# A change to a kernel

A Trainium2 kernel in Tile for eight cores. Each change is traced through the code before it is run; then its result is given, and at the end why.

## The inputs

From the reference program:

~~~python
D_MODEL = 1024
BATCH = 1
SEQ = 512
DEPTH = 1
CHUNK = 64
HG_HEADS = 4
HG_DK = 128
HG_DV = 128
HG_KWIDTH = HG_HEADS * HG_DK
HG_VWIDTH = HG_HEADS * HG_DV
GDN_HEADS = 4
GDN_DK = 128
GDN_DV = 128
GDN_QK = GDN_HEADS * GDN_DK
GDN_V = GDN_HEADS * GDN_DV
CONV_K = 4
PEER_HEADS = 8
PEER_DKEY = 256
PEER_NKEYS = 128
PEER_TOPK = 16
PEER_EXPERTS = PEER_NKEYS * PEER_NKEYS
PEER_BLOCK = 128
EPS = 1e-6
IN_SIZES = (HG_KWIDTH, HG_KWIDTH, HG_VWIDTH, HG_VWIDTH, 2 * GDN_QK + GDN_V, GDN_V, GDN_HEADS, GDN_HEADS, D_MODEL, D_MODEL)
IN_COLS = sum(IN_SIZES)
kernel_name = "hybrid_hgrn2_gdn_peer_adaln"
_drawn_inputs = setup_float32
def setup_float32(seed: int = 0) -> dict:
    key = jax.random.key(0)
    ks = jax.random.split(key, 24)
    f32 = jnp.float32
    nrm = lambda k, shp, s: (jax.random.normal(k, shp, f32) * s)
    dt = jnp.exp(jax.random.uniform(ks[10], (DEPTH, GDN_HEADS), f32, minval=math.log(1e-3), maxval=math.log(1e-1)))
    return {
        'x': nrm(ks[0], (BATCH, SEQ, D_MODEL), 1.0),
        'c': nrm(ks[1], (BATCH, D_MODEL), 1.0),
        'ada_w': nrm(ks[2], (DEPTH, D_MODEL, 6 * D_MODEL), 0.5 * D_MODEL ** -0.5),
        'ada_b': nrm(ks[3], (DEPTH, 6 * D_MODEL), 0.01),
        'norm1_g': 1.0 + nrm(ks[4], (DEPTH, D_MODEL), 0.02),
        'norm2_g': 1.0 + nrm(ks[5], (DEPTH, D_MODEL), 0.02),
        'final_g': 1.0 + nrm(ks[6], (D_MODEL,), 0.02),
        'w_in': nrm(ks[7], (DEPTH, D_MODEL, IN_COLS), D_MODEL ** -0.5),
        'hg_lb_logits': nrm(ks[8], (DEPTH, HG_KWIDTH), 0.5),
        'hg_norm_g': 1.0 + nrm(ks[9], (DEPTH, HG_DV), 0.02),
        'gdn_conv_w': nrm(ks[11], (DEPTH, CONV_K, 2 * GDN_QK + GDN_V), CONV_K ** -0.5),
        'gdn_a_log': jnp.log(jax.random.uniform(ks[12], (DEPTH, GDN_HEADS), f32, minval=1.0, maxval=16.0)),
        'gdn_dt_bias': dt + jnp.log(-jnp.expm1(-dt)),
        'gdn_norm_g': 1.0 + nrm(ks[13], (DEPTH, GDN_DV), 0.02),
        'w_branch_hg': nrm(ks[14], (DEPTH, HG_VWIDTH, D_MODEL), HG_VWIDTH ** -0.5),
        'w_branch_gdn': nrm(ks[15], (DEPTH, GDN_V, D_MODEL), GDN_V ** -0.5),
        'w_out': nrm(ks[16], (DEPTH, D_MODEL, D_MODEL), D_MODEL ** -0.5),
        'peer_wq': nrm(ks[17], (DEPTH, D_MODEL, PEER_HEADS * PEER_DKEY), D_MODEL ** -0.5),
        'peer_subkeys': nrm(ks[18], (DEPTH, PEER_HEADS, 2, PEER_NKEYS, PEER_DKEY // 2), (PEER_DKEY // 2) ** -0.5),
        'peer_u': nrm(ks[19], (DEPTH, PEER_EXPERTS, D_MODEL), D_MODEL ** -0.5),
        'peer_v': nrm(ks[20], (DEPTH, PEER_EXPERTS, D_MODEL), PEER_HEADS ** -0.5),
    }
def setup_float32(seed=0):
    import zlib
    import numpy as np
    out = dict(_drawn_inputs(seed))
    spreads = {}
    factors = {'ada_b': 5.902,
     'norm1_g': 8.0,
     'norm2_g': 53.84,
     'final_g': 7.588,
     'hg_norm_g': 26.225,
     'gdn_a_log': 3.219,
     'gdn_norm_g': 32.762}
    for name, (base, spread) in spreads.items():
        noise = np.random.default_rng([zlib.crc32(name.encode()), seed]).standard_normal(out[name].shape)
        drawn = base * np.exp(spread * noise) if base else spread * noise
        out[name] = __import__('jax').numpy.asarray(drawn.astype(out[name].dtype))
    for name, factor in factors.items():
        out[name] = (out[name] * factor).astype(out[name].dtype)
    return out
def setup_inputs():
    return {k: jnp.asarray(v).astype(jnp.bfloat16) for k, v in setup_float32(0).items()}
~~~

## The kernel

This version passes the check below. Parts that the changes do not touch are left out, as marked.

~~~python
from concourse import mybir
import concourse.bass as bass
import numpy as np
F16 = mybir.dt.float16
F32 = mybir.dt.float32
BF = mybir.dt.bfloat16
I32 = mybir.dt.int32
A = mybir.AluOpType
AF = mybir.ActivationFunctionType
AX = mybir.AxisListType.X
G8 = [list(range(8))]
W8 = ("core_a", "core_b", "hbm")
EPS = 1e-6
def input_shard_spec():
    return {
        "ada_w": (None, W8, None),
        "c": (None, W8),
        "peer_wq": (None, None, W8),
        "peer_subkeys": (None, W8, None, None, None),
        "peer_u": (None, W8, None),
        "peer_v": (None, W8, None),
        "gdn_a_log": (None, ("core_a", "core_b")),
        "gdn_dt_bias": (None, ("core_a", "core_b")),
    }
# ... lines 25 to 43 left out
def kernel(tc, ins, outs):
    nc = tc.nc
    gp = nc.gpsimd
    class Ordered:
        def __init__(self, eng):
            self.eng = eng
        def __getattr__(self, name):
            f = getattr(self.eng, name)
            def call(*a, **k):
                r = f(*a, **k)
                if r is not None and hasattr(r, "ins"):
                    tc.keep_in_program_order(r)
                return r
            return call
    v, sc, pe, sy = Ordered(nc.vector), Ordered(nc.scalar), Ordered(nc.tensor), Ordered(nc.sync)
    ident_np, pack_np, dyn_np = _const_tables()
    identD = nc.inline_tensor(ident_np)
    packD = nc.inline_tensor(pack_np)
    dynD = nc.inline_tensor(dyn_np)
    w_in = ins["w_in"]
    def coll(out, inn, **kw):
        with tc.collective(replica_groups=G8, shared_outs=[out], sems=1) as cc:
            inc = cc.remote_dma_broadcast_einops(out, inn, remote_sem=cc.sems[0], **kw)
            cc.wait_inc(cc.sems[0], inc, acquire=[out])
    def mm(out, lhsT, rhs, start=True, stop=True):
        pe.matmul(out, lhsT=lhsT, rhs=rhs, start=start, stop=stop)
    def tt(e, out, a, b, op=A.mult):
        e.tensor_tensor(out=out, in0=a, in1=b, op=op)
    with tc.sbuf_pool(name="per", bufs=1) as per:
        ppc = tc.tile_pool(name="ps", bufs=5, space=bass.MemoryType.PSUM)
        pp = ppc.__enter__()
        plc = tc.tile_pool(name="lg", bufs=3, space=bass.MemoryType.PSUM)
        plp = plc.__enter__()
        def ps(name, shape=(128, 512), dt=F32):
            return pp.tile(list(shape), dt, name=name, tag="ps")
        def pslong(name, shape=(128, 512), dt=F32):
            return plp.tile(list(shape), dt, name=name, tag="lg")
# ... lines 81 to 83 left out
        slot = (nc.tensor.partition_id() // 2) * 2
        ident = per.tile([128, 128], F16, name="ident")
        identb = per.tile([128, 128], BF, name="identb")
        identf = per.tile([128, 64], F32, name="identf")
        pack = per.tile([128, 128 + 128 + 192 + 7 * 128], F16, name="pack")
        dyn = per.tile([128, 8], F32, name="dyn")
# ... lines 90 to 93 left out
        onesb = per.tile([128, 128], BF, name="onesb")
        mh = per.tile([128, 4], F32, name="mh")
        cA = per.tile([128, 68], F32, name="cA")
        cB = per.tile([128, 18], F32, name="cB")
        mods = per.tile([128, 48], F32, name="mods")
        a2 = per.tile([128, 8], F32, name="a2")
        UT = per.tile([128, 8, 2048], BF, name="UT")
        wq = per.tile([128, 8, 256], BF, name="wq")
        skT = per.tile([128, 2, 128], BF, name="skT")
        x1T = per.tile([128, 8, 64], F32, name="x1T")
        h2T = per.tile([128, 2, 8, 32], F16, name="h2T")
        H2 = per.tile([128, 2, 8, 8, 32], F16, name="H2")
        v.memset(onesb[:], 1.0)
        ph = per.tile([128, 2], F32, name="ph")
        def rstd(pool, name, p, n, scale, eps, parts=128):
            t = pool.tile([parts, n], F32, name=name + "s")
            v.tensor_scalar(out=t[:], in0=p, scalar1=scale, scalar2=eps, op0=A.mult, op1=A.add)
            r = pool.tile([parts, n], F32, name=name + "r")
            tt(gp, r[:], t[:], mh[0:parts, 0:n], A.pow)
            return r
# ... lines 114 to 117 left out
        ada = pa.tile([128, 6144], BF, name="ada")
        cc_t = pa.tile([128, 1], BF, name="cc_t")
        vecA = pa.tile([68, 128], BF, name="vecA")
        vecB = pa.tile([18, 128], BF, name="vecB")
        xt = pa.tile([128, 2, 1024], BF, name="xt")
        xh = pa.tile([3, 1024], BF, name="xh")
        xo = pa2.tile([64, 1024], BF, name="xo")
        Wh = pa.tile([128, 8, 8, 128], BF, name="Wh")
        Wab = pa.tile([128, 8, 8], BF, name="Wab")
        Wg = pa.tile([128, 8, 512], BF, name="Wg")
        Wbh = pa2.tile([128, 4, 1024], BF, name="Wbh")
        Wbg = pa2.tile([128, 4, 1024], BF, name="Wbg")
        Wo = pa2.tile([128, 8, 1024], BF, name="Wo")
        sk = pa2.tile([128, 2, 128], BF, name="sk")
        alog = pa.tile([128, 2], BF, name="alog")
        def wload(j):
            sy.dma_start(out=Wh[:, :, j, :], in_=w_in[0, :, bass.ds(h * 128 + 512 * j, 128)].rearrange("(k p) c -> p k c", p=128))
        dum = pa.tile([128, 512], BF, name="dum")
        gp.memset(dum[:], 0.0)
        gp.memset(mh[:], -0.5)
        gp.memset(ph[:], 0.5)
        attT = pa.tile([128, 2, 128], F16, name="attT")
        def warm_pe(n, lhsT=None, rhs=None):
            pd = pslong("pdum")
            l = dum[:, 0:128] if lhsT is None else lhsT
            r = dum[:] if rhs is None else rhs
            for _ in range(n):
                mm(pd[0:l.shape[-1], 0:r.shape[-1]], l, r)
        sc.dma_start(out=cc_t[:], in_=ins["c"][:, :].rearrange("o p -> p o"))
        sc.dma_start(out=ident[:], in_=identD[:, :])
        sy.dma_start(out=xh[:], in_=ins["x"][0, bass.ds(half * 253, 3), :])
        sy.dma_start(out=ada[:, 0:2048], in_=ins["ada_w"][0, :, 0:2048])
        for t in range(2):
            sy.dma_start(out=xt[:, t, :], in_=ins["x"][0, bass.ds(half * 256 + 128 * t, 128), :])
        gp.dma_start(out=vecA[0:48, :], in_=ins["ada_b"][0, :].rearrange("(r p) -> r p", p=128))
        gp.dma_start(out=vecA[48:56, :], in_=ins["norm1_g"][0, :].rearrange("(r p) -> r p", p=128))
        sy.dma_start(out=vecA[56:68, :], in_=ins["gdn_conv_w"][0].rearrange("t (j c) -> j t c", j=3)[:, :, bass.ds(h * 128, 128)])
        wload(5)
        gp.dma_start(out=alog[:, 0:1], in_=ins["gdn_a_log"][:, :].to_broadcast([128, 1]))
        gp.dma_start(out=alog[:, 1:2], in_=ins["gdn_dt_bias"][:, :].to_broadcast([128, 1]))
        gp.memset(attT[:], 0.0)
        warm_pe(8)
        cf = pa.tile([128, 1], F32, name="cf")
        silc = pa.tile([128, 1], F16, name="silc")
# ... lines 162 to 165 left out
        ssx = pa.tile([128, 2], F32, name="ssx")
        ssh = pa.tile([3, 1], F32, name="ssh")
        sqd = pa.tile([128, 1024], BF, name="sqd")
        sqd2 = pa.tile([128, 1024], BF, name="sqd2")
        sc.activation(out=sqd[0:3, :], in_=xh[:], func=AF.Square, accum_out=ssh[:])
        rsh = rstd(pa, "rsh", ssh[:], 1, 1.0 / 1024, EPS, parts=3)
        mp = pa.tile([128, 16], F32, name="mp")
# ... lines 173 to 176 left out
        mr0 = pa.tile([128, 8, 16], F32, name="mr0")
        coll(mr0[:], mp[:], repeat="R p f -> S p R f")
        v.tensor_copy(Wh[0:1, 0, 4, 0:1], mp[0:1, 0:1])
        wload(4)
        sy.dma_start(out=Wab[:], in_=w_in[0, :, 4096:4104].rearrange("(k p) c -> p k c", p=128))
        sy.dma_start(out=dyn[:], in_=dynD[:, bass.ds(pid * 8, 8)])
        wload(1)
        sy.dma_start(out=pack[:], in_=packD[:, :])
        wload(0)
        wload(6)
        wload(2)
        sy.dma_start(out=ada[:, 2048:6144], in_=ins["ada_w"][0, :, 2048:6144])
        wload(3)
        wload(7)
        sy.dma_start(out=Wg[:], in_=w_in[0, :, bass.ds(h * 512 + 4104, 512)].rearrange("(k p) c -> p k c", p=128))
        sy.dma_start(out=vecB[0:8, :], in_=ins["norm2_g"][0, :].rearrange("(r p) -> r p", p=128))
        sy.dma_start(out=vecB[8:16, :], in_=ins["final_g"][:].rearrange("(r p) -> r p", p=128))
        sy.dma_start(out=vecB[16:17, :], in_=ins["hg_norm_g"][:, :])
        sy.dma_start(out=vecB[17:18, :], in_=ins["gdn_norm_g"][:, :])
        sy.dma_start(out=xo[0:32, :], in_=ins["x"][0, bass.ds(pid * 32, 32), :])
        sy.dma_start(out=xo[32:64, :], in_=ins["x"][0, bass.ds(pid * 32 + 256, 32), :])
        sy.dma_start(out=sk[:], in_=ins["peer_subkeys"][0, 0].rearrange("z n d -> n z d"))
        NT0 = 2
        for q in range(NT0):
            sy.dma_start_transpose(out=UT[:, :, q * 256:(q + 1) * 256], in_=ins["peer_u"][0, q * 256:(q + 1) * 256, :])
        sy.dma_start(out=Wbh[:], in_=ins["w_branch_hg"][0].rearrange("(k p) c -> p k c", p=128))
        sy.dma_start(out=Wbg[:], in_=ins["w_branch_gdn"][0].rearrange("(k p) c -> p k c", p=128))
        pv = ps("pv", (128, 1024), BF)
        pe.transpose(pv[:, 0:68], vecA[:], identb[0:68, 0:68])
# ... lines 206 to 209 left out
        ea = pa.tile([128, 1], F32, name="ea")
        sc.activation(out=ea[:], in_=alog[:, 0:1], func=AF.Exp)
        spd = pa.tile([128, 1], F32, name="spd")
        sc.activation(out=spd[:], in_=ea[:], func=AF.Softplus)
        xn = pa.tile([128, 2, 1024], F16, name="xn")
        xnh = pa.tile([3, 1024], F16, name="xnh")
        v.tensor_scalar(out=xnh[:], in0=xh[:], scalar1=rsh[:], scalar2=None, op0=A.mult)
        dg = pa.tile([128, 12, 128], F16, name="dg")
# ... lines 218 to 235 left out
        a1 = pa.tile([128, 8], F32, name="a1")
        v.scalar_tensor_tensor(out=a1[:], in0=mods[:, 8:16], scalar=1.0, in1=cA[:, 48:56], op0=A.add, op1=A.mult)
        hT = pa.tile([128, 8, 259], F16, name="hT")
        hh = pa.tile([128, 8, 3], F32, name="hh")
# ... lines 240 to 242 left out
        Wab2 = pa.tile([128, 8, 2], F16, name="Wab2")
        Wab3 = pa.tile([128, 8, 2], F32, name="Wab3")
        wtmp = pa.tile([128, 8, 8], F32, name="wtmp")
# ... lines 246 to 258 left out
        tri32 = pa.tile([128, 128], F32, name="tri32")
        gp.tensor_copy(tri32[:], tri16)
        dtb = pa.tile([128, 1], F32, name="dtb")
        gp.tensor_copy(dtb[:], alog[:, 1:2])
        def proj(j, lo, name, p=None, ks=range(8)):
            p = ps(name) if p is None else p
            for k in ks:
                mm(p[:, 0:259 - lo], Wh[:, k, j, :], hT[:, k, lo:259], k == 0, k == 7)
            return p
        ext = pa.tile([128, 3, 259], F16, name="ext")
        tg = pa.tile([128, 3, 256], F16, name="tg")
        kq = pa.tile([128, 2, 256], F16, name="kq")
        vs = pa.tile([128, 256], F16, name="vs")
        sq = pa.tile([128, 2, 256], BF, name="sq")
        ab = pa.tile([128, 2, 2], F32, name="ab")
        pms = pslong("pms")
        pb = pms[:, 16:272]
        F_ = pa.tile([128, 256], F16, name="F_")
        Kt = pa.tile([128, 256], F16, name="Kt")
        Qt = pa.tile([128, 256], F16, name="Qt")
        th = pa.tile([128, 256], F32, name="th")
        tq = pa.tile([128, 256], F16, name="tq")
        def conv_mm(i, j):
            p = ps("cv%d" % i)
            for tap in range(4):
                mm(p[:, 0:256], dg[:, 4 * (j - 4) + tap, :], ext[:, i, tap:tap + 256], tap == 0, tap == 3)
            return p
        def conv_post(i, p):
            sc.activation(out=tg[:, i, :], in_=p[:, 0:256], func=AF.Tanh, scale=0.5)
            o = vs[:] if i == 2 else kq[:, i, :]
            v.scalar_tensor_tensor(out=o, in0=tg[:, i, :], scalar=1.0, in1=p[:, 0:256], op0=A.add, op1=A.mult)
            if i < 2:
                tt(v, sq[:, i, :], o, o)
        def conv_dots(i):
            for t in range(2):
                ts = slice(128 * t, 128 * t + 128)
                mm(pkk[:, 256 * i + 128 * t:256 * i + 128 * t + 128], kq[:, 0, ts], kq[:, i, ts])
            for t in range(2):
                ts = slice(128 * t, 128 * t + 128)
                mm(pms[:, 4 + 2 * i + t:5 + 2 * i + t], sq[:, i, ts], onesb[:, 0:1])
        for t in range(2):
            for k in range(8):
                mm(pms[:, 2 * t:2 * t + 2], hT[:, k, 3 + 128 * t:131 + 128 * t], Wab2[:, k, :], k == 0, k == 7)
        v.tensor_copy(ab[:], pms[:, 0:4].rearrange("p (t c) -> p t c", t=2))
        p5 = proj(5, 0, "pj5")
        spl = pa.tile([128, 2], F32, name="spl")
        sc.activation(out=spl[:], in_=ab[:, :, 1], func=AF.Softplus, bias=dtb[:, 0:1])
        bt = pa.tile([128, 2, 2], F32, name="bt")
        sc.activation(out=bt[:, 1, :], in_=ab[:, :, 0], func=AF.Tanh, scale=0.5)
        beta = bt[:, 0, :]
        ld = pa.tile([128, 2], F32, name="ld")
# ... lines 310 to 312 left out
        ldb = pa.tile([128, 2, 128], F32, name="ldb")
# ... lines 314 to 316 left out
        for t in range(2):
            mm(pb[:, 128 * t:128 * t + 128], ldb[:, t, :], tri32[:])
        mm(pms[:, 8:10], tri32[:], ld[:])
        v.tensor_scalar(out=beta, in0=bt[:, 1, :], scalar1=0.5, scalar2=0.5, op0=A.mult, op1=A.add)
        pkk = pslong("pkk")
        conv_post(0, pc0)
        conv_dots(0)
        bc = pa.tile([128, 2], F32, name="bc")
        v.tensor_copy(bc[:], pms[:, 8:10])
        dec = pa.tile([128, 2, 128], F32, name="dec")
        for t in range(2):
            v.tensor_scalar(out=dec[:, t, :], in0=pb[:, 128 * t:128 * t + 128], scalar1=bc[:, t:t + 1], scalar2=0.0, op0=A.subtract, op1=A.min)
        decT = pa.tile([128, 2, 128], F16, name="decT")
# ... lines 330 to 333 left out
        sk2 = pa.tile([128, 3, 2], F32, name="sk2")
        v.tensor_scalar(out=sk2[:, 0, :], in0=pms[:, 4:6], scalar1=4 * EPS, scalar2=None, op0=A.add)
        v.reciprocal(sk2[:, 1, :], sk2[:, 0, :])
        gk = pa.tile([128, 2, 2], F32, name="gk")
# ... lines 338 to 340 left out
        BT = pa.tile([128, 2, 128], F16, name="BT")
        for t in range(2):
            v.scalar_tensor_tensor(out=BT[:, t, :], in0=pkk[:, 128 * t:128 * t + 128], scalar=g[:, t:t + 1], in1=decT[:, t, :], op0=A.mult, op1=A.mult)
        NB = pa.tile([128, 7, 2, 128], F16, name="NB")
        def mkNB(l, e):
            tt(e, NB[:, l], BT[:], lmask[:, l].unsqueeze(1).to_broadcast([128, 2, 128]))
        mkNB(0, v)
        idb = ident[:].unsqueeze(1).to_broadcast([128, 2, 128])
        Tm = pa.tile([128, 2, 128], F16, name="Tm0")
        TT = pa.tile([128, 2, 128], F16, name="TT0")
# ... lines 351 to 360 left out
        def f_pq():
            proj(0, 3, "", pq, range(4, 8))
            sc.activation(out=tq[:], in_=pq[:, 0:256], func=AF.Tanh, scale=0.5)
            v.scalar_tensor_tensor(out=Qt[:], in0=tq[:], scalar=1.0, in1=pq[:, 0:256], op0=A.add, op1=A.mult)
        def f_p6a():
            box["p6"] = proj(6, 0, "pj6", None, range(4))
        def f_p6b():
            proj(6, 0, "", box["p6"], range(4, 8))
            sc.copy(ext[:, 2, :], box["p6"][:, 0:259])
        def f_hg0():
            hg_small(0)
            tt(v, Qt[:], Qt[:], F_[:])
        v.tensor_scalar(out=ngk, in0=g, scalar1=-1.0, scalar2=None, op0=A.mult)
        sqk = pa.tile([128, 2], F32, name="sqk")
        v.tensor_scalar(out=sk2[:, 2, :], in0=sk2[:, 0, :], scalar1=0.25, scalar2=None, op0=A.mult)
        tt(gp, sqk[:], sk2[:, 2, :], ph[:], A.pow)
        eq = pa.tile([128, 2], F32, name="eq")
        ebT = pa.tile([128, 2, 128], F16, name="ebT")
        e3 = pa.tile([128, 3, 2], F32, name="e3")
        e3i = pa.tile([128, 3, 2], F32, name="e3i")
# ... lines 381 to 384 left out
        aqk = pa.tile([128, 2, 128], F16, name="aqk")
        Vhg = pa.tile([128, 2, 128], F16, name="Vhg")
        Keb = pa.tile([128, 2, 128], F16, name="Keb")
        kd = pa.tile([128, 2, 128], F16, name="kd")
        Vg = pa.tile([128, 2, 128], F16, name="Vg")
        qe = pa.tile([128, 2, 128], F16, name="qe")
        gS = pa.tile([128, 8, 4, 32], F16, name="gS")
        gR = pa2.tile([128, 8, 4, 32], F16, name="gR")
        sgn = pa.tile([128, 2, 256], F32, name="sgn")
        tgo = pa.tile([128, 2, 256], F16, name="tgo")
        Gf = pa.tile([128, 2], F32, name="Gf")
        K7 = pa.tile([128, 2, 128], F16, name="K7")
        S1l = pa.tile([128, 2, 128], F16, name="S1l")
        st = pa.tile([128, 160], F32, name="st")
        stv = st[:, 0:128].bitcast(F16).rearrange("p (a b) -> p a b", a=2)
        def gate(c, ks=range(8)):
            if ks[0] == 0:
                box["gt%d" % c] = ps("pgt%d" % c)
            p = box["gt%d" % c]
            for k in ks:
                mm(p[:, 0:256], Wg[:, k, 128 * c:128 * c + 128], hT[:, k, 3:259], k == 0, k == 7)
            if ks[-1] == 7:
                sc.activation(out=gS[:, :, c, :], in_=p[:, 0:256].rearrange("p (s t) -> p s t", s=8), func=AF.Tanh, scale=0.5)
        box = {}
        def hg_small(li):
            for t in range(2):
                for b in range(4):
                    cs = slice(128 * t + 32 * b, 128 * t + 32 * b + 32)
                    mm(box["pl"][32 * b:32 * b + 32, li, 32 * t:32 * t + 32], Kt[:, cs], Qt[:, cs])
        Gp = F_
        def hg_level(l):
# ... lines 416 to 425 left out
            else:
                for t in range(2):
                    c0 = 128 * t
                    mm(plb[0:64, t, 64:128], Kt[:, c0:c0 + 64], Qt[:, c0 + 64:c0 + 128])
            n = 256 // (2 * m)
            Gv = Gp[:].rearrange("p (n b) -> p n b", b=2)
            Kv = Kt[:].rearrange("p (n b m) -> p n b m", b=2, m=m)
            Qv = Qt[:].rearrange("p (n b m) -> p n b m", b=2, m=m)
            Gn = pa.tile([128, n], F16, name="G%d" % l)
            tt(v, Kv[:, :, 0, :], Kv[:, :, 0, :], Gv[:, :, 1:2].to_broadcast([128, n, m]))
            tt(v, Qv[:, :, 1, :], Qv[:, :, 1, :], Gv[:, :, 0:1].to_broadcast([128, n, m]))
            tt(v, Gn[:], Gv[:, :, 0], Gv[:, :, 1])
            Gp = Gn
        def f_conv1():
            box["c1"] = conv_mm(1, 4)
            return lambda: conv_post(1, box["c1"])
        def f_conv2():
            box["c2"] = conv_mm(2, 6)
            return lambda: conv_post(2, box["c2"])
        def f_ptk():
            p = box["ptk"] = ps("ptk", (128, 2, 128), F16)
            for t in range(2):
                pe.transpose(p[:, t, :], kq[:, 0, 128 * t:128 * t + 128], ident[:])
            sc.activation(out=e3[:], in_=e3i[:], func=AF.Exp)
            def post():
                for t in range(2):
                    v.tensor_scalar(out=Keb[:, t, :], in0=p[:, t, :], scalar1=e3[:, 0, t:t + 1], scalar2=None, op0=A.mult)
                    v.tensor_scalar(out=kd[:, t, :], in0=p[:, t, :], scalar1=e3[:, 2, t:t + 1], scalar2=None, op0=A.mult)
            return post
        def f_qdots():
            conv_dots(1)
            sc.activation(out=ebT[:], in_=pb.rearrange("p (a b) -> p a b", a=2), func=AF.Exp)
            def post():
                v.tensor_scalar(out=eq[:], in0=pms[:, 6:8], scalar1=EPS / 128, scalar2=4 * EPS * EPS / 128, op0=A.mult, op1=A.add)
                v.scalar_tensor_tensor(out=aqk[:], in0=pkk[:, 256:512].rearrange("p (a b) -> p a b", a=2), scalar=1.0 / 128, in1=decT[:], op0=A.mult, op1=A.mult)
                v.scalar_tensor_tensor(out=qe[:], in0=kq[:, 1, :].rearrange("p (a b) -> p a b", a=2), scalar=1.0 / 128, in1=ebT[:], op0=A.mult, op1=A.mult)
            return post
        def f_pvv(t):
            if t == 0:
                box["pvv"] = ps("pvv")
            p = box["pvv"]
            for k in range(8):
                mm(p[:, 128 * t:128 * t + 128], hT[:, k, 3 + 128 * t:131 + 128 * t], Wh[:, k, 2, :], k == 0, k == 7)
            if t == 0:
                return None
            return lambda: sc.copy(Vhg[:], p[:, 0:256].rearrange("p (a b) -> p a b", a=2))
        def f_ptv():
            p = ps("ptv", (128, 2, 128), F16)
            for t in range(2):
                pe.transpose(p[:, t, :], vs[:, 128 * t:128 * t + 128], ident[:])
            def post():
                for t in range(2):
                    sc.activation(out=Vg[:, t, :], in_=p[:, t, :], func=AF.Copy, scale=sqk[:, t:t + 1])
            return post
        def f_pm2():
            p = ps("pm2")
            for j in range(32):
                mm(p[:, j:j + 1], ada[:, 2048 + 128 * j:2176 + 128 * j], silc[:])
            return lambda: v.tensor_copy(st[:, 128:160], p[:, 0:32])
        def f_og(i, j, ks):
            if ks[0] == 0:
                box["og%d" % i] = ps("pg%d" % j)
            p = proj(j, 3, "", box["og%d" % i], ks)
            if ks[-1] < 7:
                return None
            def post():
                sc.activation(out=tgo[:, i, :], in_=p[:, 0:256], func=AF.Tanh, scale=0.5)
                v.scalar_tensor_tensor(out=sgn[:, i, :], in0=tgo[:, i, :], scalar=1.0, in1=p[:, 0:256], op0=A.add, op1=A.mult)
            return post
        def f_k7():
            v.tensor_copy(Gf[:], Gp[:])
            p = ps("pk7", (128, 2, 128), F16)
            for t in range(2):
                pe.transpose(p[:, t, :], Kt[:, 128 * t:128 * t + 128], ident[:])
            return lambda: sc.copy(K7[:], p[:])
        X2 = pa.tile([128, 2, 2, 128], F16, name="X2")
        att6 = pa.tile([128, 6, 64], F32, name="att6")
        att32 = pa.tile([128, 64], F16, name="att32")
        def f_att1():
            pl = box["pl"]
            tt(v, att6[:].rearrange("p l (a b) -> p l a b", a=2), pl[:, 0:6, :].rearrange("p l (a b) -> p l a b", a=2),
               hmask.unsqueeze(2).to_broadcast([128, 6, 2, 32]))
        def f_att2():
            plb = box["plb"]
            with nc.allow_low_precision("one non-zero term per sum"):
                v.tensor_reduce(out=att32[:], in_=att6[:].rearrange("p l f -> p f l"), axis=AX, op=A.add)
            for b in range(2):
                v.tensor_copy(attT[64 * b:64 * b + 32, :, 64 * b + 32:64 * b + 64], plb[64 * b:64 * b + 32, :, 64 * b + 32:64 * b + 64])
            v.tensor_copy(attT[0:64, :, 64:128], plb[0:64, :, 64:128])
        def f_att3():
            for b in range(4):
                v.tensor_copy(attT[32 * b:32 * b + 32, :, 32 * b:32 * b + 32], att32[32 * b:32 * b + 32, :].rearrange("p (a b) -> p a b", a=2))
            v.tensor_scalar(out=X2[:, 0, 0, :], in0=Qt[:, 0:128], scalar1=flag, scalar2=None, op0=A.mult)
            v.tensor_scalar(out=X2[:, 0, 1, :], in0=Qt[:, 128:256], scalar1=flag, scalar2=Gf[:, 0:1], op0=A.mult, op1=A.mult)
        def f_pS():
            p = ps("pS", (128, 2, 128))
            for t in range(2):
                mm(p[:, t, :], K7[:, t, :], Vhg[:, t, :])
            def post():
                sc.copy(S1l[:], p[:])
                v.scalar_tensor_tensor(out=stv[:, 0, :], in0=S1l[:, 0, :], scalar=Gf[:, 1:2], in1=p[:, 1, :], op0=A.mult, op1=A.add)
            return post
        def inv_level(l, Tm, TT, f1, f2):
            pz = ps("pz%d" % l, (128, 4, 128))
            if 2 <= l + 1 <= 6:
                mkNB(l + 1, v)
            for t in range(2):
                mm(pz[:, t, :], NB[:, l, t, :], Tm[:, t, :], True, False)
                mm(pz[:, t, :], ident[:], ident[:], False, True)
            Z = pa.tile([128, 2, 128], F16, name="Z%d" % l, tag="Z%d" % (l % 2))
            sc.copy(Z[:], pz[:, 0:2, :])
            f1()
            TT2 = pa.tile([128, 2, 128], F16, name="TT%d" % l, tag="TT%d" % (l % 2))
            Tm2 = None
            if l < 6:
                ptm = ps("ptm%d" % l, (128, 2, 128))
                for t in range(2):
                    mm(ptm[:, t, :], TT[:, t, :], Z[:, t, :])
                Tm2 = pa.tile([128, 2, 128], F16, name="Tm%d" % l, tag="Tm%d" % (l % 2))
                sc.copy(Tm2[:], ptm[:])
            pt = ps("pt%d" % l, (128, 2, 128))
            for t in range(2):
                mm(pt[:, t, :], Z[:, t, :], TT[:, t, :])
            v.tensor_copy(TT2[:], pt[:])
            f2()
            return Tm2, TT2
        pend = []
        def slot_run(*fs):
            def run():
                old = list(pend)
                pend.clear()
                for f in fs:
                    r = f()
                    if r is not None:
                        pend.append(r)
                for r in old:
                    r()
            return run
        box["pl"] = pslong("pl", (128, 8, 64))
        def hg(l):
            def run():
                if l == 5:
                    box["plb"] = pslong("plb", (128, 2, 128))
                hg_level(l)
            return run
        box["plb"] = None
        def f_vecb():
            p = ps("pvb", (128, 1024), BF)
            pe.transpose(p[:, 0:18], vecB[:], identb[0:18, 0:18])
            def post():
                v.tensor_copy(cB[:], p[:, 0:18])
                v.tensor_scalar(out=ng[:], in0=cB[:, 16:18], scalar1=0.5, scalar2=None, op0=A.mult)
            return post
        ng = pa.tile([128, 2], F32, name="ng")
        fl = [
            (slot_run(f_pq, f_conv1), slot_run(f_p6a, f_hg0)),
            (slot_run(f_p6b, hg(0)), slot_run(hg(1), f_conv2)),
            (slot_run(f_qdots, hg(2)), slot_run(lambda: f_pvv(0), hg(3))),
            (slot_run(lambda: f_pvv(1), hg(4)), slot_run(lambda: f_og(0, 3, range(4)), hg(5))),
            (slot_run(lambda: f_og(0, 3, range(4, 8)), hg(6), f_k7), slot_run(f_pm2, f_ptk, f_att1)),
            (slot_run(f_pS, f_ptv, lambda: gate(0, range(4))), slot_run(f_vecb)),
        ]
        for l in range(1, 7):
            Tm, TT = inv_level(l, Tm, TT, *fl[l - 1])
        gate(0, range(4, 8))
        pwa, pwb = ps("pwa", (128, 2, 128)), ps("pwb", (128, 2, 128))
        vnb = pa.tile([128, 2, 128], F16, name="vnb")
        Wt = pa.tile([128, 2, 128], F16, name="Wt")
        pc = pslong("pc", (128, 4, 128))
        pca, pcb = ps("pca", (128, 128)), ps("pcb", (128, 128))
        C0 = pa.tile([128, 128], F16, name="C0")
        M1T = pa.tile([128, 128], F16, name="M1T")
        M0 = pa.tile([128, 128], F16, name="M0")
        mm(pwb[:, 1, :], TT[:, 1, :], Keb[:, 1, :])
        mm(pwa[:, 0, :], TT[:, 0, :], Vg[:, 0, :])
        mm(pwa[:, 1, :], TT[:, 1, :], Vg[:, 1, :])
        f_og(1, 7, range(3))
        sc.activation(out=Wt[:, 1, :], in_=pwb[:, 1, :], func=AF.Copy, scale=ngk[:, 1:2])
        v.tensor_scalar(out=vnb[:, 0, :], in0=pwa[:, 0, :], scalar1=g[:, 0:1], scalar2=None, op0=A.mult)
        v.tensor_scalar(out=vnb[:, 1, :], in0=pwa[:, 1, :], scalar1=g[:, 1:2], scalar2=None, op0=A.mult)
        mm(pcb[:], Wt[:, 1, :], kd[:, 1, :])
        mm(pca[:], kd[:, 0, :], vnb[:, 0, :])
        f_og(1, 7, range(3, 5))
        v.scalar_tensor_tensor(out=M1T[:], in0=ident[:], scalar=e3[:, 1, 1:2], in1=pcb[:], op0=A.mult, op1=A.add)
        sc.copy(C0[:], pca[:])
        mm(pc[:, 3, :], kd[:, 1, :], vnb[:, 1, :], True, False)
        og1 = f_og(1, 7, range(5, 8))
        mm(pc[:, 3, :], M1T[:], C0[:], False, True)
        mm(pwb[:, 0, :], TT[:, 0, :], Keb[:, 0, :])
        sc.copy(stv[:, 1, :], pc[:, 3, :])
        allst = pa2.tile([128, 8, 160], F32, name="allst")
        coll(allst[:], st[:], repeat="R p f -> S p R f")
        allh = allst[:].bitcast(F16).rearrange("p r f -> p (r f)")
        sc.activation(out=Wt[:, 0, :], in_=pwb[:, 0, :], func=AF.Copy, scale=ngk[:, 0:1])
        og1()
        f_att2()
        f_att3()
        mm(pc[:, 2, :], kd[:, 0, :], Wt[:, 0, :])
        v.scalar_tensor_tensor(out=M0[:], in0=ident[:], scalar=e3[:, 1, 0:1], in1=pc[:, 2, :], op0=A.mult, op1=A.add)
        pX = ps("pX", (128, 4, 128))
        for t in range(2):
            mm(pX[:, t, :], Wt[:, t, :], aqk[:, t, :])
        Xg = pa.tile([128, 2, 128], F16, name="Xg")
        tt(v, Xg[:], pX[:, 0:2, :], qe[:], A.add)
        v.tensor_copy(Wo[0:1, 0, 0:1], Xg[0:1, 0, 0:1])
        sy.dma_start(out=Wo[:, 0:4, :], in_=ins["w_out"][0, 0:512].rearrange("(k p) c -> p k c", p=128))
        gate(1)
        slot_run()()
        mm(pX[:, 2, :], M0[:], Xg[:, 1, :])
        v.tensor_scalar(out=X2[:, 1, 0, :], in0=Xg[:, 0, :], scalar1=flag, scalar2=None, op0=A.mult)
        v.tensor_scalar(out=X2[:, 1, 1, :], in0=pX[:, 2, :], scalar1=flag, scalar2=None, op0=A.mult)
        gate(2)
        po = [pslong("po%d" % i, (128, 256)) for i in range(2)]
        pst = ps("pst")
        osq = pa.tile([128, 2, 256], BF, name="osq")
        yS = pa2.tile([128, 8, 2, 32], F16, name="yS")
        yR = pa2.tile([128, 8, 2, 32], F16, name="yR")
        yt = pa.tile([128, 2, 256], F32, name="yt")
        for i in range(2):
            for t in range(2):
                o = po[i][:, 128 * t:128 * t + 128]
                if i == 0:
                    mm(o, Vhg[:, t, :], attT[:, t, :], True, False)
                    if t:
                        mm(o, S1l[:, 0, :], Qt[:, 128:256], False, False)
                else:
                    mm(o, vnb[:, t, :], aqk[:, t, :], True, False)
                    if t:
                        mm(o, C0[:], Xg[:, 1, :], False, False)
                mm(o, allh[:, bass.ds(slot * 320 + 128 * i, 128)], X2[:, i, t, :], False, True)
            sc.activation(out=osq[:, i, :], in_=po[i][:], func=AF.Square)
        for i in range(2):
            for t in range(2):
                mm(pst[:, 2 * i + t:2 * i + t + 1], osq[:, i, 128 * t:128 * t + 128], onesb[:, 0:1])
        so = pa.tile([128, 4], F32, name="so")
        ro = pa.tile([128, 4], F32, name="ro")
        v.tensor_scalar(out=so[:, 0:2], in0=pst[:, 0:2], scalar1=1.0 / 128, scalar2=4 * EPS, op0=A.mult, op1=A.add)
        v.scalar_tensor_tensor(out=so[:, 2:4], in0=pst[:, 2:4], scalar=1.0 / 128, in1=eq[:], op0=A.mult, op1=A.add)
        tt(gp, ro[:], so[:], mh[:, 0:4], A.pow)
        for i in range(2):
            v.scalar_tensor_tensor(out=yt[:, i, :], in0=po[i][:], scalar=ng[:, i:i + 1], in1=sgn[:, i, :], op0=A.mult, op1=A.mult)
        pxo = ps("pxo", (128, 8, 64), BF)
        for k in range(8):
            pe.transpose(pxo[:, k, :], xo[:, 128 * k:128 * k + 128], identb[0:64, 0:64])
        sc.copy(x1T[:], pxo[:])
        psk = ps("psk", (128, 2, 128), BF)
        for z in range(2):
            pe.transpose(psk[:, z, :], sk[:, z, :], identb[:])
        sc.copy(skT[:], psk[:])
        gate(3)
        rob = pa.tile([128, 4, 128], F16, name="rob")
        v.tensor_copy(rob[:], ro[:].unsqueeze(2).to_broadcast([128, 4, 128]))
        pro = ps("pro", (128, 4, 128))
        for i in range(4):
            mm(pro[:, i, :], rob[:, i, :], ident[:])
        for i in range(2):
            tt(v, yS[:, :, i, :], yt[:, i, :].rearrange("p (s t) -> p s t", s=8), pro[:, 2 * i:2 * i + 2, :].rearrange("p a b -> p (a b)").rearrange("p (s t) -> p s t", s=8))
        with tc.collective(replica_groups=G8, shared_outs=[gR[:], yR[:]], sems=1) as cc:
            inc = cc.remote_dma_broadcast_einops(gR[:], gS[:], remote_sem=cc.sems[0], rearrange="R p S c t -> S p R c t")
            inc += cc.remote_dma_broadcast_einops(yR[:], yS[:], remote_sem=cc.sems[0], rearrange="R p S c t -> S p R c t")
            cc.wait_inc(cc.sems[0], inc, acquire=[gR[:], yR[:]])
        v.tensor_reduce(out=mods[:, 16:48], in_=allst[:, :, 128:160].rearrange("p r f -> p f r"), axis=AX, op=A.add)
        v.scalar_tensor_tensor(out=mods[:, 16:48], in0=mods[:, 16:48], scalar=0.5, in1=cA[:, 16:48], op0=A.mult, op1=A.add)
        v.scalar_tensor_tensor(out=a2[:], in0=mods[:, 32:40], scalar=1.0, in1=cB[:, 0:8], op0=A.add, op1=A.mult)
        gth = pa2.tile([128, 8], F32, name="gth")
        v.tensor_scalar(out=gth[:], in0=mods[:, 16:24], scalar1=0.5, scalar2=None, op0=A.mult)
        warm_pe(5, lhsT=yS[:, 0].rearrange("p c t -> p (c t)"), rhs=Wbh[:, 0, 0:512])
        p1c.__exit__(None, None, None)
        pvc = tc.sbuf_pool(name="pV", bufs=1, side="left", reuse_waits="tile")
        pvp = pvc.__enter__()
        Vt = pvp.tile([128, 16, 1024], BF, name="Vt")
        def vload(q):
            sy.dma_start(out=Vt[:, 2 * q:2 * q + 2, :], in_=ins["peer_v"][0, 256 * q:256 * q + 256].rearrange("(k p) c -> p k c", p=128))
        v.tensor_copy(Wo[0:1, 4, 0:1], yS[0:1, 0, 0, 0:1])
        sy.dma_start(out=Wo[:, 4:8, :], in_=ins["w_out"][0, 512:1024].rearrange("(k p) c -> p k c", p=128))
        v.tensor_copy(wq[0:1, 0, 0:1], yS[0:1, 0, 0, 0:1])
        v.tensor_copy(Vt[0:1, 0, 0:1], yS[0:1, 0, 0, 0:1])
        sy.dma_start(out=wq[:], in_=ins["peer_wq"][0].rearrange("(k p) c -> p k c", p=128))
        for q in range(2):
            vload(q)
        yv = yR[:].rearrange("p (h e) c t -> p h e c t", e=2)
        gv = gR[:].rearrange("p (h e) c t -> p h e c t", e=2)
        mg = pa2.tile([128, 2, 2, 4, 32], F16, name="mg")
        mt = pa2.tile([128, 2, 2, 2, 4, 32], F16, name="mt")
        for hb in range(2):
            for i, W in enumerate((Wbh, Wbg)):
                p = ps("pbr%d%d" % (i, hb), (128, 2, 4, 32))
                for j in range(4):
                    for hh_ in range(4):
                        c0 = 512 * hb + 128 * j
                        mm(p[:, :, j, :], W[:, hh_, c0:c0 + 128], yv[:, hh_, :, i, :], hh_ == 0, hh_ == 3)
                v.scalar_tensor_tensor(out=mt[:, i, hb], in0=gv[:, 2 * i + hb], scalar=1.0, in1=p[:], op0=A.add, op1=A.mult)
            tt(v, mg[:, hb], mt[:, 0, hb], mt[:, 1, hb], A.add)
        yg = pa2.tile([128, 8, 64], F32, name="yg")
        yp = pa2.tile([128, 8, 64], F32, name="yp")
        xsq = pa2.tile([128, 8, 64], BF, name="xsq")
        pn = pslong("pn")
        pyl = [ps("py%d" % hf, (128, 4, 64)) for hf in range(2)]
        def wo(hf, ks):
            for j in range(4):
                for k in ks:
                    mm(pyl[hf][:, j, :], Wo[:, k, 512 * hf + 128 * j:512 * hf + 128 * j + 128], mg[:, k // 4, :, k % 4, :], k == 0 and j == 0, k == 7 and j == 3)
        wo(0, range(4))
        wo(1, range(4))
        for hf in range(2):
            js = slice(4 * hf, 4 * hf + 4)
            py = pyl[hf]
            wo(hf, range(4, 8))
            tt(v, yp[:, js, :], py[:], gth[:, js].unsqueeze(2).to_broadcast([128, 4, 64]))
            tt(v, x1T[:, js, :], x1T[:, js, :], yp[:, js, :], A.add)
            sc.activation(out=xsq[:, js, :], in_=x1T[:, js, :], func=AF.Square)
            tt(v, yg[:, js, :], x1T[:, js, :], a2[:, js].unsqueeze(2).to_broadcast([128, 4, 64]))
        warm_pe(2, lhsT=mg[:, 1, 1].rearrange("p c t -> p (c t)"), rhs=Wo[:, 0, 0:512])
        for k in range(8):
            mm(pn[0:64, 0:1], xsq[:, k, :], onesb[:, 0:1], k == 0, k == 7)
        rn = rstd(pa2, "rn", pn[0:64, 0:1], 1, 1.0 / 1024, EPS, parts=64)
        rnb = pa2.tile([64, 128], F32, name="rnb")
        v.tensor_copy(rnb[:], rn[:].to_broadcast([64, 128]))
        prn = ps("prn")
        mm(prn[:, 0:64], rnb[:], identf[0:64, :])
        for e in range(2):
            es_ = slice(32 * e, 32 * e + 32)
            tt(v, yg[:, :, es_], yg[:, :, es_], prn[:, es_].unsqueeze(1).to_broadcast([128, 8, 32]))
            tt(v, h2T[:, e], yg[:, :, es_], mods[:, 24:32].unsqueeze(2).to_broadcast([128, 8, 32]), A.add)
        with tc.collective(replica_groups=G8, shared_outs=[H2[:, 0], H2[:, 1]], sems=2) as cc:
            for e in range(2):
                inc = cc.remote_dma_broadcast_einops(H2[:, e].rearrange("p r k t -> p r (k t)"), h2T[:, e].rearrange("p k t -> p (k t)"),
                                                     remote_sem=cc.sems[e], repeat="R p f -> S p R f")
            for e in range(2):
                cc.wait_inc(cc.sems[e], inc, acquire=[H2[:, e]])
        for q in range(NT0, 8):
            sy.dma_start_transpose(out=UT[:, :, q * 256:(q + 1) * 256], in_=ins["peer_u"][0, q * 256:(q + 1) * 256, :])
        warm_pe(5, lhsT=h2T[:, 0, 0:4].rearrange("p k t -> p (k t)"), rhs=Wo[:, 0, 0:512])
        p2c.__exit__(None, None, None)
        plc.__exit__(None, None, None)
        ppc.__exit__(None, None, None)
        with tc.sbuf_pool(name="pB", bufs=1, side="right", reuse_waits="tile") as pb_, \
                tc.tile_pool(name="psu", bufs=2, space=bass.MemoryType.PSUM) as psu, \
                tc.tile_pool(name="psg", bufs=2, space=bass.MemoryType.PSUM) as psg, \
                tc.tile_pool(name="psv", bufs=4, space=bass.MemoryType.PSUM) as psv:
            def pt_(pool, name, shape=(128, 512), dt=F32):
                return pool.tile(list(shape), dt, name=name, tag="t")
            def hcols(k):
                return H2[:, :, :, k, :]
            act = pb_.tile([128, 16, 512], F16, name="act")
            nu = 0
            def uphase(n):
                nonlocal nu
                for il in range(nu, min(16, nu + n)):
                    p = pt_(psu, "pu%d" % il)
                    for k in range(8):
                        mm(p[:], UT[:, k, 128 * il:128 * il + 128], hcols(k), k == 0, k == 7)
                    sc.activation(out=act[:, il, :], in_=p[:], func=AF.Gelu)
                nu = min(16, nu + n)
            iokey = pb_.tile([128, 128], I32, name="iokey")
# ... lines 781 to 786 left out
            codef = pb_.tile([128, 50], F32, name="codef")
            codei = pb_.tile([128, 50], I32, name="codei")
# ... lines 789 to 791 left out
            def scores(e):
                for t in range(2):
                    psc.append(pt_(psv, "psc%d%d" % (e, t), (128, 2, 128)))
                    for z in range(2):
                        c0 = 256 * e + 128 * t
                        mm(psc[-1][:, z, :], qT[:, z, c0:c0 + 128], skT[:, z, :])
            def lists(e, hook=lambda: None):
                def tl(name, shape, dt):
                    return pb_.tile(shape, dt, name="%s%d" % (name, e), tag=name)
# ... lines 801 to 842 left out
                L = tl("L", [128, 3, 2, 16], F16)
# ... lines 844 to 866 left out
            LR = [pb_.tile([128, 3, 32], F16, name="LR%d" % e) for e in range(2)]
            LTs = [pb_.tile([16, 8, 3, 32], F16, name="LT%d" % e) for e in range(2)]
            def send_lists(e, L):
                LT = LTs[e]
                for t in range(2):
                    pL = pt_(psg, "pL%d%d" % (e, t), (128, 3, 128), F16)
                    for q in range(3):
                        pe.transpose(pL[0:16, q, :], L[:, q, t, :], ident[:])
                    sc.copy(LT[:, 4 * t:4 * t + 4, :, :].rearrange("p s q t -> p q s t"), pL[0:16, :, :].rearrange("p q (s t) -> p q s t", s=4))
                coll(LR[e][:].rearrange("p q t -> p (q t)"), LT[:].rearrange("p s q t -> p s (q t)"), rearrange="R k S f -> S (R k) f")
            GS = [pb_.tile([128, 8, 16, 32], F16, name="GS%d" % e) for e in range(2)]
            GR = [pb_.tile([128, 8, 16, 32], F16, name="GR%d" % e) for e in range(2)]
            iop = iota.rearrange("p (a b) -> p a b", b=2).unsqueeze(1).to_broadcast([128, 8, 64, 2])
            def routing_start(e):
                LD = pb_.tile([128, 3, 32, 2], F16, name="LD%d" % e, tag="LD")
                v.tensor_copy(LD[:], LR[e][:].unsqueeze(3).to_broadcast([128, 3, 32, 2]))
                return LD
            def routing_v(e, LD, g):
                a_ = pb_.tile([128, 8, 128], F16, name="oA%d%d" % (e, g), tag="oA%d" % g)
                b_ = pb_.tile([128, 8, 128], F16, name="oB%d%d" % (e, g), tag="oB%d" % g)
                def bc2(q):
                    return LD[:, q, 8 * g:8 * g + 8, :].unsqueeze(2).to_broadcast([128, 8, 64, 2])
                av = a_[:].rearrange("p t (a b) -> p t a b", b=2)
                bv = b_[:].rearrange("p t (a b) -> p t a b", b=2)
                tt(v, av, iop, bc2(1), A.is_equal)
                tt(v, av, av, bc2(0))
                tt(v, bv, iop, bc2(2), A.is_equal)
                return a_, b_
            def routing_p(e, g, ab):
                for q in range(2):
                    p = pt_(psg, "pG%d" % (8 * e + 2 * g + q), (128, 4, 128))
                    for t in range(4):
                        mm(p[:, t, :], ab[1][:, 4 * q + t, :], ab[0][:, 4 * q + t, :])
                    t0 = 8 * g + 4 * q
                    sc.copy(GS[e][:, :, :, t0:t0 + 4], p[:].rearrange("p t (s i) -> p s i t", s=8))
            def send_g(e):
                coll(GR[e][:].rearrange("p r i t -> p r (i t)"), GS[e][:].rearrange("p s i t -> p s (i t)"), rearrange="R p S f -> S p R f")
            def weigh(e):
                for g in range(4):
                    av = act[:, 4 * g:4 * g + 4, 256 * e:256 * e + 256].rearrange("p i (r t) -> p i r t", r=8)
                    tt(v, av, av, GR[e][:, :, 4 * g:4 * g + 4, :].rearrange("p r i t -> p i r t"))
            def vphase(e, ds, oS):
                for d in ds:
                    p = pt_(psv, "pV%d%d" % (e, d), (128, 256))
                    for il in range(16):
                        mm(p[:], Vt[:, il, 128 * d:128 * d + 128], act[:, il, 256 * e:256 * e + 256], il == 0, il == 15)
                    sc.copy(oS[:, :, d - ds[0], :], p[:].rearrange("p (s t) -> p s t", s=8))
            def vsend(oS, oR):
                coll(oR[:].rearrange("p r d t -> p r (d t)"), oS[:].rearrange("p s d t -> p s (d t)"), rearrange="R p S f -> S p R f")
            def vsum(e, ds, oR, x2, x2q, x2g, pnf, pfo):
                n = len(ds)
                d0 = ds[0]
                pz = pt_(psu, "pz%d%d" % (e, d0), (128, 8, 32))
                for r in range(8):
                    mm(pz[:, 0:n, :], ident[:], oR[:, r], r == 0, r == 7)
                for d in ds:
                    v.scalar_tensor_tensor(out=x2[:, d, :], in0=pz[:, d - d0, :], scalar=mods[:, 40 + d:41 + d],
                                           in1=x1T[:, d, 32 * e:32 * e + 32], op0=A.mult, op1=A.add)
                xs = x2[:, d0:d0 + n, :]
                tt(v, x2q[:, d0:d0 + n, :], xs, xs)
                tt(v, x2g[:, d0:d0 + n, :], xs, cB[:, 8 + d0:8 + d0 + n].unsqueeze(2).to_broadcast([128, n, 32]))
            def vnorm(ds, x2, x2q, x2g, pnf, pfo):
                for d in ds:
                    mm(pnf[0:32, 0:1], x2q[:, d, :], onesb[:, 0:1], d == 0, d == 7)
                for d in ds:
                    pe.transpose(pfo[d // 4][0:32, 128 * (d % 4):128 * (d % 4) + 128], x2g[:, d, :], identb[:])
            def finish(e, x2g, pnf, pfo):
                t = pb_.tile([32, 1], F32, name="rft%d" % e)
                v.tensor_scalar(out=t[:], in0=pnf[0:32, 0:1], scalar1=1.0 / 1024, scalar2=EPS, op0=A.mult, op1=A.add)
                rf = pb_.tile([32, 1], F32, name="rf%d" % e)
                tt(gp, rf[:], t[:], mh[0:32, 0:1], A.pow)
                fo = pb_.tile([32, 1024], BF, name="fo%d" % e)
                sc.activation(out=fo[:, 0:512], in_=pfo[0][0:32, :], func=AF.Copy, scale=rf[:])
                v.tensor_scalar(out=fo[:, 512:1024], in0=pfo[1][0:32, :], scalar1=rf[:], scalar2=None, op0=A.mult)
                fa = UT[0:32, :, 1024 * e:1024 * e + 1024]
                coll(fa, fo[:], repeat="R p f -> S p R f")
                nc.sync.dma_start(out=outs[0][0, 256 * e:256 * e + 256, :].rearrange("(r t) d -> t r d", r=8), in_=fa)
            def xtiles(e):
                return (pb_.tile([128, 8, 32], F32, name="x2%d" % e), pb_.tile([128, 8, 32], BF, name="x2q%d" % e),
                        pb_.tile([128, 8, 32], BF, name="x2g%d" % e), pt_(psu, "pnf%d" % e),
                        [pt_(psg, "pfo%d%d" % (e, i), (128, 512), BF) for i in range(2)])
            def opair(e, i, n):
                return [pb_.tile([128, 8, n, 32], F16, name="o%s%d%d" % (c, e, i)) for c in "SR"]
            qT = pb_.tile([128, 2, 512], F16, name="qT")
# ... lines 951 to 963 left out
            def vrest():
                v.tensor_copy(Vt[0:1, 4, 0:1], LR[0][0:1, 0, 0:1])
                for q in range(2, 8):
                    vload(q)
# ... lines 968 to 970 left out
            LD = routing_start(0)
# ... lines 972 to 976 left out
            LD = routing_start(1)
# ... lines 978 to 1012 left out
~~~

## The check

Each version is built for the chip and then run in the instruction-level simulator with its race detector on. The run must end, and the outputs must be finite and agree with the reference within bounds. A version can fail by a data race, a semaphore race, a deadlock, NaN or inf, wrong values, a read of memory that it has not written, or a refusal by the build. The simulator fills memory that was never written with NaN and refuses most reads of bytes that still belong to an earlier tile. Tile gives a tile its slot at its first write; tiles of one tag take their slots in the order in which the code first writes them, while other ready work may be reordered; a deadlock over slots is found when the kernel is built.

## Change 1, to the kernel above

~~~diff
--- before.py
+++ after.py
@@ -582,12 +582,11 @@
             (slot_run(f_p6b, hg(0)), slot_run(hg(1), f_conv2)),
             (slot_run(f_qdots, hg(2)), slot_run(lambda: f_pvv(0), hg(3))),
             (slot_run(lambda: f_pvv(1), hg(4)), slot_run(lambda: f_og(0, 3, range(4)), hg(5))),
-            (slot_run(lambda: f_og(0, 3, range(4, 8)), hg(6), f_k7), slot_run(f_pm2, f_ptk, f_att1)),
-            (slot_run(f_pS, f_ptv, lambda: gate(0, range(4))), slot_run(f_vecb)),
+            (slot_run(lambda: f_og(0, 3, range(4, 8))), slot_run(hg(6), f_k7, f_ptk, f_att1)),
+            (slot_run(f_ptv, lambda: gate(0, range(3))), slot_run(f_vecb, f_pS, f_pm2)),
         ]
         for l in range(1, 7):
             Tm, TT = inv_level(l, Tm, TT, *fl[l - 1])
-        gate(0, range(4, 8))
         pwa, pwb = ps("pwa", (128, 2, 128)), ps("pwb", (128, 2, 128))
         vnb = pa.tile([128, 2, 128], F16, name="vnb")
         Wt = pa.tile([128, 2, 128], F16, name="Wt")
@@ -599,17 +598,17 @@
         mm(pwb[:, 1, :], TT[:, 1, :], Keb[:, 1, :])
         mm(pwa[:, 0, :], TT[:, 0, :], Vg[:, 0, :])
         mm(pwa[:, 1, :], TT[:, 1, :], Vg[:, 1, :])
-        f_og(1, 7, range(3))
         sc.activation(out=Wt[:, 1, :], in_=pwb[:, 1, :], func=AF.Copy, scale=ngk[:, 1:2])
         v.tensor_scalar(out=vnb[:, 0, :], in0=pwa[:, 0, :], scalar1=g[:, 0:1], scalar2=None, op0=A.mult)
         v.tensor_scalar(out=vnb[:, 1, :], in0=pwa[:, 1, :], scalar1=g[:, 1:2], scalar2=None, op0=A.mult)
         mm(pcb[:], Wt[:, 1, :], kd[:, 1, :])
         mm(pca[:], kd[:, 0, :], vnb[:, 0, :])
-        f_og(1, 7, range(3, 5))
         v.scalar_tensor_tensor(out=M1T[:], in0=ident[:], scalar=e3[:, 1, 1:2], in1=pcb[:], op0=A.mult, op1=A.add)
         sc.copy(C0[:], pca[:])
+        slot_run()()
+        f_att2()
         mm(pc[:, 3, :], kd[:, 1, :], vnb[:, 1, :], True, False)
-        og1 = f_og(1, 7, range(5, 8))
+        f_og(1, 7, range(3))
         mm(pc[:, 3, :], M1T[:], C0[:], False, True)
         mm(pwb[:, 0, :], TT[:, 0, :], Keb[:, 0, :])
         sc.copy(stv[:, 1, :], pc[:, 3, :])
@@ -617,9 +616,7 @@
         coll(allst[:], st[:], repeat="R p f -> S p R f")
         allh = allst[:].bitcast(F16).rearrange("p r f -> p (r f)")
         sc.activation(out=Wt[:, 0, :], in_=pwb[:, 0, :], func=AF.Copy, scale=ngk[:, 0:1])
-        og1()
-        f_att2()
-        f_att3()
+        og1 = f_og(1, 7, range(3, 8))
         mm(pc[:, 2, :], kd[:, 0, :], Wt[:, 0, :])
         v.scalar_tensor_tensor(out=M0[:], in0=ident[:], scalar=e3[:, 1, 0:1], in1=pc[:, 2, :], op0=A.mult, op1=A.add)
         pX = ps("pX", (128, 4, 128))
@@ -627,13 +624,15 @@
             mm(pX[:, t, :], Wt[:, t, :], aqk[:, t, :])
         Xg = pa.tile([128, 2, 128], F16, name="Xg")
         tt(v, Xg[:], pX[:, 0:2, :], qe[:], A.add)
-        v.tensor_copy(Wo[0:1, 0, 0:1], Xg[0:1, 0, 0:1])
-        sy.dma_start(out=Wo[:, 0:4, :], in_=ins["w_out"][0, 0:512].rearrange("(k p) c -> p k c", p=128))
-        gate(1)
-        slot_run()()
+        v.tensor_copy(Wo[0:1, 0, 0:1], M0[0:1, 0:1])
+        sy.dma_start(out=Wo[:, 0:6, :], in_=ins["w_out"][0, 0:768].rearrange("(k p) c -> p k c", p=128))
+        gate(0, range(3, 8))
         mm(pX[:, 2, :], M0[:], Xg[:, 1, :])
         v.tensor_scalar(out=X2[:, 1, 0, :], in0=Xg[:, 0, :], scalar1=flag, scalar2=None, op0=A.mult)
         v.tensor_scalar(out=X2[:, 1, 1, :], in0=pX[:, 2, :], scalar1=flag, scalar2=None, op0=A.mult)
+        og1()
+        f_att3()
+        gate(1)
         gate(2)
         po = [pslong("po%d" % i, (128, 256)) for i in range(2)]
         pst = ps("pst")
@@ -696,8 +695,8 @@
         Vt = pvp.tile([128, 16, 1024], BF, name="Vt")
         def vload(q):
             sy.dma_start(out=Vt[:, 2 * q:2 * q + 2, :], in_=ins["peer_v"][0, 256 * q:256 * q + 256].rearrange("(k p) c -> p k c", p=128))
-        v.tensor_copy(Wo[0:1, 4, 0:1], yS[0:1, 0, 0, 0:1])
-        sy.dma_start(out=Wo[:, 4:8, :], in_=ins["w_out"][0, 512:1024].rearrange("(k p) c -> p k c", p=128))
+        v.tensor_copy(Wo[0:1, 6, 0:1], yS[0:1, 0, 0, 0:1])
+        sy.dma_start(out=Wo[:, 6:8, :], in_=ins["w_out"][0, 768:1024].rearrange("(k p) c -> p k c", p=128))
         v.tensor_copy(wq[0:1, 0, 0:1], yS[0:1, 0, 0, 0:1])
         v.tensor_copy(Vt[0:1, 0, 0:1], yS[0:1, 0, 0, 0:1])
         sy.dma_start(out=wq[:], in_=ins["peer_wq"][0].rearrange("(k p) c -> p k c", p=128))
~~~

### Trace

**Step 1. The hunks.**
- `fl[4]`: the first slot keeps only `f_og(0,3,4..8)`; `hg(6), f_k7` join `f_ptk, f_att1` in the second; `f_pm2` leaves. Tag "ps": `pg3, pk7, ptk`; tag "lg": `plb, pl`.
- `fl[5]`: the first slot has `f_ptv, gate(0, range(3))`; the second has `f_vecb, f_pS, f_pm2`. Tag "ps": `ptv, pgt0, pvb, pS, pm2`.
- `gate(0, range(4, 8))` after the loop goes; `gate(0, range(3, 8))` comes after the `Wo` load.
- `f_og(1,7,...)` is split 0..2 and 3..7 and starts later (`pg7`). `slot_run()()` and `f_att2()` move up behind the `C0` copy; `og1()`, `f_att3()` and `gate(1)` move down.
- The `Wo` load becomes 0:6 behind an `M0` marker, the second load 6:8 behind `yS`.

**Step 2. Do the moved hg functions still see finished data?** `hg(6)` runs `hg_level(6)`, partly left out; its printed `else` branch writes `plb[0:64, t, 64:128]`, then scales `Kt` and `Qt` and leaves `Gp` with n = 256/128 = 2 columns. `f_k7` follows in the same tuple, so `Gf` copies two columns and `pk7` transposes the final `Kt`. `f_att1` reads `pl[:, 0:6]`, and no later write of `pl` is printed. `f_att2` reads `plb` after `hg(6)`. This closes by the order within the tuple.

**Step 3. Which posts run when?** `slot_run` saves `old = list(pend)`, clears, runs its functions, then runs `old`.
- l=5, f1: `pend = [og0 post]`.
- l=5, f2: `hg(6)`, `f_k7`, `f_ptk`, `f_att1`; then the og0 post. `pend = [K7 copy, ptk post]`.
- l=6, f1: `f_ptv`, `gate(0, range(3))`; then the K7 copy and the ptk post. `pend = [ptv post]`.
- l=6, f2: `f_vecb`, `f_pS`, `f_pm2`; then the ptv post. `pend = [vecb post, pS post, pm2 post]`.
`K7` is written before `f_pS` reads it, and `Vg` before `pwa` needs it. The three remaining posts wait for the moved `slot_run()()`, which stands before `coll(allst[:], st[:], ...)`, so `st[:, 128:160]` and `stv[:, 0, :]` are filled in time by program order. The data order is sound; the tiles stay occupied meanwhile.

**Step 4. Are five "ps" slots enough up to the end of the loop?** The pool is `tc.tile_pool(name="ps", bufs=5, space=bass.MemoryType.PSUM)`, all tiles with `tag="ps"`. A tile counts as held if its last access comes later in the code.
- l=5, f2: `pg3`, `pk7`, `ptk` held; then `pg3` is freed.
- `pz6`: held `pk7, ptk`, making 3; freed by `sc.copy(Z[:], ...)`.
- `ptv`, then `pgt0`: held `pk7, ptk, ptv, pgt0` = 4. The old posts free `pk7` and `ptk`.
- l=6 has no `ptm`. `pt6`: held `ptv, pgt0, pt6` = 3; `v.tensor_copy(TT2[:], pt[:])` frees `pt6` before f2.
- `pvb`, `pS`, `pm2`: held `ptv, pgt0, pvb, pS, pm2` = 5. It fits exactly. The ptv post then frees `ptv`, leaving four.
`pgt0` stays held because `gate` reads it only under `if ks[-1] == 7`, and `range(3)` ends at 2.

**Step 5. What happens at the first matmuls after the loop?** The code has `mm(pwb[:, 1, :], TT[:, 1, :], Keb[:, 1, :])`, then `mm(pwa[:, 0, :], TT[:, 0, :], Vg[:, 0, :])`. `pwa` and `pwb` are separate `ps(...)` tiles. The first takes the fifth slot: `pgt0, pvb, pS, pm2, pwb`. The second needs a sixth. Which of the five can be released without `pwa`?
- `pwb`: its last access is `sc.activation(out=Wt[:, 0, :], in_=pwb[:, 0, :], ...)`, fed by a matmul long after `pwa`.
- `pgt0`: needs `gate(0, range(3, 8))`, matmuls after `pwa` on the ordered `pe`.
- `pvb`: read by `v.tensor_copy(cB[:], p[:, 0:18])` in the late `slot_run()()`. In front of it on `v` stands `vnb[:, 0, :]` with `in0=pwa[:, 0, :]`.
- `pm2`: read by `v.tensor_copy(st[:, 128:160], p[:, 0:32])`, behind the same `vnb` instructions on `v`.
- `pS`: read by `sc.copy(S1l[:], p[:])`, behind `sc.copy(C0[:], pca[:])`, whose `pca` matmul follows `pwa` on `pe`; its other reader is on `v`, also behind `vnb`.

**Step 6. Could reordering break the circle?** `pe`, `v` and `sc` are `Ordered` wrappers whose every instruction goes through `tc.keep_in_program_order(r)`, so the `pvb` read cannot pass the `vnb` read, nor a later gate matmul pass the `pwa` matmul. Tiles of one tag are also first written in code order. The circle is: `pwa` waits for a slot; the slots wait for posts; the posts wait behind instructions that read `pwa` or its products.

Was this tight before? Formerly `f_pm2` posted in l=6 f1, `f_pS` in l=6 f2, and the tanh of `gate(0, range(4, 8))` freed `pgt0`. At `pwa` only `pvb` and `pwb` were held. The later peak `pvb, pwb, pwa, pg7, pcb` was five, and `pca` then took the slot freed by the `vnb` reads of `pwa`. The count agrees with a passing five.

**Step 7. The "lg" tag.** `pms` and `pkk` have their last printed reads in the `f_qdots` post, before `plb`; `plb` and `pc` can take those slots. `po0` and `po1` come after `f_att1`, `f_att2` and the `pc` reads. This closes with three slots.

**Step 8. Accumulation groups.** `pgt0` and `pg7` stay open across other matmuls. Each has a bank of its own, and the Trainium skill states that `first_mm` clears bits only in its own bank and quadrants; `k == 0` occurs once for each. `pc[:, 3, :]` is open while `f_og` writes `pg7`, another bank. No fault here.

**Step 9. The later moves.** `og1` comes from `range(3, 8)` with `ks[-1] = 7`, so it is a callable, and it writes `sgn` before `yt`. `f_att3` fills `attT` and `X2[:, 0]` before the `po` matmuls. `M0` is written before its marker read. `Wo` loads 0:6 and 6:8 cover rows 0:768 and 768:1024 of `w_out`, eight blocks in all. These close.

**Step 10. Weighing.** The single fault is in step 5: six "ps" tiles must be live at the first write of `pwa` with five slots, on every schedule the ordered engines permit. Slot deadlocks are found when the kernel is built, ahead of any wrong number. The forecast is a deadlock over the "ps" slots at `pwa`.

Verdict before the run: it deadlocks (chance of passing: 3 in 100).

### Result

The version deadlocked.

~~~text
concourse.bass_interp.DeadlockException: Deadlock detected!
Tile pwa_805 (needed by I-816, InstMatmult from kernel.py::53) is waiting for a slot of tag 'ps' of pool 'ps' (bufs=5); all of that tag's slots are held by pS_767, pgt0_751, pm2_770, pvb_765, pwb_806.
If the tiles on a line above must be live at the same time, raise bufs= for their tag or give some of them another tag.
Core 0, ins I-817, InstMatmult from kernel.py::53 deadlocked waiting for instruction I-816, InstMatmult from kernel.py::53 to start in instruction I-817
Core 0, ins I-819, InstTensorScalarPtr from kernel.py::53 deadlocked waiting for instruction I-816, InstMatmult from kernel.py::53 to complete in instruction I-819
Core 0, ins I-823, InstTensorScalarPtr from kernel.py::53 deadlocked waiting for instruction I-821, InstMatmult f
~~~

## Trying a fix

Step 5 found this fault. The message names `pwa` as waiting on tag 'ps' with bufs=5, held by `pS`, `pgt0`, `pm2`, `pvb` and `pwb`. The repair must run the three pending posts before `pwa` is first written, so `slot_run()()` moves ahead of the `pwb` matmul.

~~~diff
--- before.py
+++ after.py
@@ -596,4 +596,5 @@
         M1T = pa.tile([128, 128], F16, name="M1T")
         M0 = pa.tile([128, 128], F16, name="M0")
+        slot_run()()
         mm(pwb[:, 1, :], TT[:, 1, :], Keb[:, 1, :])
         mm(pwa[:, 0, :], TT[:, 0, :], Vg[:, 0, :])
@@ -606,5 +607,4 @@
         v.scalar_tensor_tensor(out=M1T[:], in0=ident[:], scalar=e3[:, 1, 1:2], in1=pcb[:], op0=A.mult, op1=A.add)
         sc.copy(C0[:], pca[:])
-        slot_run()()
         f_att2()
         mm(pc[:, 3, :], kd[:, 1, :], vnb[:, 1, :], True, False)
~~~

The posts release `pvb`, `pS` and `pm2` with no need of `pwa`. At `pwa` the held tiles are `pgt0`, `pwb`, `pwa`; at `pca` they are `pgt0`, `pwb`, `pcb`, `pca`, within five. Later `pgt0`, `pg7` and `pX` also fit. No tile is added, and `st` is still filled before its collective. The remaining risk is a fault in the moved hg work or left-out lines that the deadlock hid, which seems small. Chance of passing: 90 in 100.

The patched version passed the check.

The run confirms that reading `pvb`, `pS` and `pm2` before `pwa` opens the circle, and that nothing hidden failed; the patched version was not run on a chip. "must run the three pending posts" is too strong: `pwa` lacked a single slot. The patch cures the fault but gives up the posts' place behind the `C0` copy, so their reads precede `vnb`. By the same count, taking `f_vecb` out of the last slot should also leave `pwa` a slot; that was not tried.

## Why change 1 failed

The rule that decides the case is that a tile's first write waits until a slot of its tag is free, so it never starts when the last use of every holder stands behind that write, or behind an instruction that needs its result, through data or through program order that the kernel fixes. The message gives the first half, `keep_in_program_order` the second. Before the change the late `slot_run()()` was harmless: it had only the `f_vecb` post to run, and `gate(0, range(4, 8))` closed `pgt0` ahead of `pwa`.

On a chip. The build stops while the instructions are being ordered, so no program exists and nothing reaches a chip.

The trace in hindsight. Steps 3 to 6 decided it: the deferred posts, the count of five and the ordered engines. Step 6 leaves the measure of step 4 in its recount of the passing version: both `vnb` reads of `pwa` stand before the `pcb` matmul, so by that measure `pwa` is no longer held at `pcb`. The peak by that measure comes at `pca`, with `pvb, pwb, pg7, pcb, pca`, still five, so the forecast does not change. Step 2 rested on `hg_level`, partly left out, and step 7 asserted the "lg" order of `plb` and `pc` without counting it out. The deadlocked run could not test these, nor the groups and later moves of steps 8 and 9; the patched version keeps them and passed the check.

To carry over. When a change defers the last uses of tiles or splits an accumulation around new tiles of the same tag, count the live tiles at each first write against `bufs`. Where the count exceeds `bufs`, check whether any holder's last use can still run without that write; it cannot if it stands, through data or through program order fixed as by `keep_in_program_order`, behind the write or behind an instruction that needs its result.
